# A change to a kernel

A Trainium2 kernel in Tile. Each change is traced through the code before it is run; then its result is given, and at the end why.

## The reference

~~~python
import jax, jax.numpy as jnp
from jax import lax
import numpy as np
D_MODEL = 1024
BATCH = 1
SEQ = 2048
DEPTH = 2
HGRN_HEADS = 4
HGRN_KEY = 128
HGRN_VAL = 128
HGRN_KW = HGRN_HEADS * HGRN_KEY
HGRN_VW = HGRN_HEADS * HGRN_VAL
HGRN_CHUNK = 64
POOL_WINDOWS = (2, 4, 8, 16)
POOL_GROUP = 128
POOL_WIDTH = POOL_GROUP * len(POOL_WINDOWS)
FOX_HEADS = 16
FOX_HEAD_DIM = 64
FOX_WIDTH = FOX_HEADS * FOX_HEAD_DIM
FOX_BLOCK = 128
EVEN_IN = 2 * HGRN_KW + 2 * HGRN_VW + 2 * POOL_WIDTH
EVEN_MIX = HGRN_VW + POOL_WIDTH
ODD_IN = 4 * FOX_WIDTH + FOX_HEADS
N_EVEN = (DEPTH + 1) // 2
N_ODD = DEPTH // 2
EPS = 1e-6
kernel_name = 'hybrid_hgrn2_pool_fox_adaln'
def rms_norm(x, g):
    xf = x.astype(jnp.float32)
    y = xf * lax.rsqrt(jnp.mean(xf * xf, axis=-1, keepdims=True) + EPS)
    return (y * g.astype(jnp.float32)).astype(x.dtype)
def hgrn2_chunked(q, k, v, logf):
    b_, s_, h_, kd = q.shape
    vd = v.shape[-1]
    nc = s_ // HGRN_CHUNK
    def to_chunks(t):
        return t.reshape(b_, nc, HGRN_CHUNK, h_, t.shape[-1]).transpose(1, 0, 3, 2, 4)
    causal = jnp.tril(jnp.ones((HGRN_CHUNK, HGRN_CHUNK), dtype=bool))
    def step(state, inp):
        qc, kc, vc, gc = inp
        cum = jnp.cumsum(gc, axis=2)
        diff = cum[:, :, :, None, :] - cum[:, :, None, :, :]
        decay = jnp.where(causal[:, :, None], jnp.exp(jnp.minimum(diff, 0.0)), 0.0)
        scores = jnp.einsum('bhtk,bhsk,bhtsk->bhts', qc, kc, decay)
        out = (jnp.einsum('bhts,bhsv->bhtv', scores, vc)
               + jnp.einsum('bhtk,bhkv->bhtv', qc * jnp.exp(cum), state))
        last = cum[:, :, -1:, :]
        state = (jnp.exp(last[:, :, 0, :])[..., None] * state
                 + jnp.einsum('bhsk,bhsv->bhkv', kc * jnp.exp(last - cum), vc))
        return state, out
    s0 = jnp.zeros((b_, h_, kd, vd), jnp.float32)
    _, out = lax.scan(step, s0, (to_chunks(q), to_chunks(k), to_chunks(v), to_chunks(logf)))
    return out.transpose(1, 0, 3, 2, 4).reshape(b_, s_, h_, vd)
def multiscale_pool(u):
    b_, s_, _ = u.shape
    groups = u.reshape(b_, s_, len(POOL_WINDOWS), POOL_GROUP)
    csum = jnp.cumsum(groups, axis=1)
    csum = jnp.concatenate([jnp.zeros_like(csum[:, :1]), csum], axis=1)
    pos = jnp.arange(s_)
    outs = []
    for gi, w in enumerate(POOL_WINDOWS):
        cg = csum[:, :, gi]
        lagged = jnp.concatenate([jnp.zeros((b_, w - 1, POOL_GROUP), cg.dtype), cg[:, :s_ - w + 1]], axis=1)
        count = jnp.minimum(pos + 1, w).astype(cg.dtype)[None, :, None]
        outs.append((cg[:, 1:] - lagged) / count - groups[:, :, gi])
    return jnp.stack(outs, axis=2)
def even_mixer(h, w_in, lower, onorm_g, pool_w, pool_scale, w_out):
    b_, s_, _ = h.shape
    proj = (h @ w_in).astype(jnp.float32)
    cuts = [HGRN_KW, 2 * HGRN_KW, 2 * HGRN_KW + HGRN_VW, 2 * HGRN_KW + 2 * HGRN_VW,
            2 * HGRN_KW + 2 * HGRN_VW + POOL_WIDTH]
    q, f, i, g_a, u, g_b = jnp.split(proj, cuts, axis=-1)
    lb = lower.astype(jnp.float32)
    forget = lb + (1.0 - lb) * jax.nn.sigmoid(f)
    logf = jnp.log(forget)
    key = 1.0 - forget
    kh = lambda t: t.reshape(b_, s_, HGRN_HEADS, HGRN_KEY)
    o_a = hgrn2_chunked(kh(q), kh(key), i.reshape(b_, s_, HGRN_HEADS, HGRN_VAL), kh(logf))
    o_a = rms_norm(o_a, onorm_g.reshape(HGRN_HEADS, HGRN_VAL)).reshape(b_, s_, HGRN_VW) * jax.nn.silu(g_a)
    pooled = multiscale_pool(u)
    o_b = jnp.einsum('bsgc,gcd->bsgd', pooled, pool_w.astype(jnp.float32)).reshape(b_, s_, POOL_WIDTH)
    o_b = o_b * pool_scale.astype(jnp.float32) * jax.nn.silu(g_b)
    mixed = jnp.concatenate([o_a, o_b], axis=-1).astype(h.dtype)
    return mixed @ w_out
def odd_mixer(h, w_in, b_f, qnorm_g, knorm_g, w_out):
    b_, s_, _ = h.shape
    proj = (h @ w_in).astype(jnp.float32)
    q, k, v, g, fl = jnp.split(proj, [FOX_WIDTH, 2 * FOX_WIDTH, 3 * FOX_WIDTH, 4 * FOX_WIDTH], axis=-1)
    hd = lambda t: t.reshape(b_, s_, FOX_HEADS, FOX_HEAD_DIM)
    q = rms_norm(hd(q), qnorm_g).transpose(0, 2, 1, 3)
    k = rms_norm(hd(k), knorm_g).transpose(0, 2, 1, 3)
    v = hd(v).transpose(0, 2, 1, 3)
    logf = jax.nn.log_sigmoid(fl + b_f.astype(jnp.float32))
    cumf = jnp.cumsum(logf, axis=1).transpose(0, 2, 1)
    scale = FOX_HEAD_DIM ** -0.5
    outs = []
    for blk in range(s_ // FOX_BLOCK):
        q0 = blk * FOX_BLOCK
        q1 = q0 + FOX_BLOCK
        logits = (jnp.einsum('bhqd,bhkd->bhqk', q[:, :, q0:q1], k[:, :, :q1]) * scale
                  + cumf[:, :, q0:q1, None] - cumf[:, :, None, :q1])
        mask = jnp.arange(q0, q1)[:, None] >= jnp.arange(q1)[None, :]
        probs = jax.nn.softmax(jnp.where(mask, logits, -jnp.inf), axis=-1)
        outs.append(jnp.einsum('bhqk,bhkd->bhqd', probs, v[:, :, :q1]))
    o = jnp.concatenate(outs, axis=2).transpose(0, 2, 1, 3).reshape(b_, s_, FOX_WIDTH)
    o = o * jax.nn.silu(g)
    return o.astype(h.dtype) @ w_out
def setup_inputs(seed: int = 0) -> dict:
    key = jax.random.key(seed)
    ks = jax.random.split(key, 16)
    nrm = jax.random.normal
    f32 = jnp.float32
    return {
        'x': nrm(ks[0], (BATCH, SEQ, D_MODEL), f32),
        'c': nrm(ks[1], (BATCH, D_MODEL), f32),
        'norm_g': 1.0 + 0.05 * nrm(ks[2], (DEPTH, D_MODEL), f32),
        'ada_w': 0.5 * D_MODEL ** -0.5 * nrm(ks[3], (DEPTH, D_MODEL, 3 * D_MODEL), f32),
        'ada_b': 0.02 * nrm(ks[4], (DEPTH, 3 * D_MODEL), f32),
        'hgrn_lb': 0.1 * nrm(ks[5], (DEPTH + 1, HGRN_KW), f32),
        'even_w_in': D_MODEL ** -0.5 * nrm(ks[6], (N_EVEN, D_MODEL, EVEN_IN), f32),
        'hgrn_onorm_g': 1.0 + 0.05 * nrm(ks[7], (N_EVEN, HGRN_VW), f32),
        'pool_w': POOL_GROUP ** -0.5 * nrm(ks[8], (N_EVEN, len(POOL_WINDOWS), POOL_GROUP, POOL_GROUP), f32),
        'pool_scale': 1.0 + 0.05 * nrm(ks[9], (N_EVEN, POOL_WIDTH), f32),
        'even_w_out': EVEN_MIX ** -0.5 * nrm(ks[10], (N_EVEN, EVEN_MIX, D_MODEL), f32),
        'odd_w_in': D_MODEL ** -0.5 * nrm(ks[11], (N_ODD, D_MODEL, ODD_IN), f32),
        'fox_b_f': jax.random.uniform(ks[12], (N_ODD, FOX_HEADS), f32, 1.0, 4.0),
        'fox_qnorm_g': 1.0 + 0.05 * nrm(ks[13], (N_ODD, FOX_HEAD_DIM), f32),
        'fox_knorm_g': 1.0 + 0.05 * nrm(ks[14], (N_ODD, FOX_HEAD_DIM), f32),
        'odd_w_out': FOX_WIDTH ** -0.5 * nrm(ks[15], (N_ODD, FOX_WIDTH, D_MODEL), f32),
    }
def reference(x, c, norm_g, ada_w, ada_b, hgrn_lb, even_w_in, hgrn_onorm_g, pool_w, pool_scale,
              even_w_out, odd_w_in, fox_b_f, fox_qnorm_g, fox_knorm_g, odd_w_out):
    lower = jnp.cumsum(jax.nn.softmax(hgrn_lb.astype(jnp.float32), axis=0), axis=0)
    cond = jax.nn.silu(c)
    for l in range(DEPTH):
        mod = cond @ ada_w[l] + ada_b[l]
        shift, scale, gate = jnp.split(mod, 3, axis=-1)
        h = rms_norm(x, norm_g[l]) * (1.0 + scale[:, None, :]) + shift[:, None, :]
        j = l // 2
        if l % 2 == 0:
            y = even_mixer(h, even_w_in[j], lower[l], hgrn_onorm_g[j], pool_w[j], pool_scale[j], even_w_out[j])
        else:
            y = odd_mixer(h, odd_w_in[j], fox_b_f[j], fox_qnorm_g[j], fox_knorm_g[j], odd_w_out[j])
        x = x + gate[:, None, :] * y
    return x
_drawn_inputs = setup_inputs
def setup_inputs(seed=0):
    import zlib
    import numpy as np
    out = dict(_drawn_inputs(seed))
    spreads = {}
    factors = {'norm_g': 2.843,
     'ada_b': 3.086,
     'hgrn_lb': 7.319,
     'hgrn_onorm_g': 7.71,
     'pool_scale': 8.0,
     'fox_qnorm_g': 8.0,
     'fox_knorm_g': 8.0}
    for name, (base, spread) in spreads.items():
        noise = np.random.default_rng([zlib.crc32(name.encode()), seed]).standard_normal(out[name].shape)
        drawn = base * np.exp(spread * noise) if base else spread * noise
        out[name] = __import__('jax').numpy.asarray(drawn.astype(out[name].dtype))
    for name, factor in factors.items():
        out[name] = (out[name] * factor).astype(out[name].dtype)
    return out
~~~

## The kernel

This version passes the check below. Parts that the changes do not touch are left out, as marked.

~~~python
from contextlib import ExitStack
import concourse.bass as bass
import concourse.tile as tile
from concourse import mybir
from concourse.masks import make_identity
from concourse._compat import with_exitstack
F32 = mybir.dt.float32
F32R = mybir.dt.float32r
BF16 = mybir.dt.bfloat16
U8 = mybir.dt.uint8
AF = mybir.ActivationFunctionType
ALU = mybir.AluOpType
AX = mybir.AxisListType
PSUM = bass.MemoryType.PSUM
DRAM = bass.MemoryType.DRAM
P = 128
T = 2048
D = 1024
ND = D // P
SEG = 512
NSEG = T // SEG
NTB = SEG // P
NH = 16
HD = 64
EPS = 1e-6
NEG = -1e30
@with_exitstack
def trunk(ctx, tc, x, cvec, norm_g, ada_c, ada_w, ada_b, ada_bg, lbp, w0, w0o, w1, w1f, w1o,
          onorm, poolw, pscale, foxb, qkg, out):
    nc = tc.nc
    V, S, G = nc.vector, nc.scalar, nc.gpsimd
    def mm(*a, **k):
        return nc.tensor.matmul(*a, **k)
    def transpose(o, i):
        return nc.tensor.transpose(o, i, ident[0:i.shape[0], 0:i.shape[0]])
    E = ctx.enter_context
    cp = E(tc.tile_pool(name="cp", bufs=1))
    big = E(tc.tile_pool(name="big", bufs=2))
    wp = E(tc.tile_pool(name="wp", bufs=2))
    xp = E(tc.tile_pool(name="xp", bufs=5))
    qp = E(tc.tile_pool(name="qp", bufs=2))
    kp = E(tc.tile_pool(name="kp", bufs=2))
    tp = E(tc.tile_pool(name="tp", bufs=8))
    sp = E(tc.tile_pool(name="sp", bufs=2))
    ps = E(tc.tile_pool(name="ps", bufs=2, space=PSUM))
    dr = E(tc.tile_pool(name="dr", bufs=1, space=DRAM))
    S.preload_act_table_set("natural_log_exp_and_others")
    def small(shape, name, dt=F32):
        return sp.tile(shape, dt, name=name, tag=name)
    def tmp(name, dt=F32, shape=(P, 512)):
        return tp.tile(list(shape), dt, name=name, tag="tmp")
    def ps_misc(name):
        return ps.tile([P, 512], F32, name=name, tag="misc", bufs=1)
    def ps_pj(name):
        return ps.tile([P, 512], F32, name=name, tag="pj", bufs=2)
    def ps_st(name):
        return ps.tile([P, 512], F32, name=name, tag="st", bufs=2)
    def ps_o(name):
        return ps.tile([P, 512], F32, name=name, tag="o", bufs=1)
    def ps_mx(name):
        return ps.tile([P, 512], F32, name=name, tag="mx", bufs=2)
    def f(ap):
        return ap.bitcast(F32)
    ident = cp.tile([P, P], F32, name="ident")
    make_identity(nc, ident)
    identb = cp.tile([P, P], BF16, name="identb")
    make_identity(nc, identb)
    mq = cp.tile([P, SEG], BF16, name="mq")
    G.memset(mq, 0.0)
    G.affine_select(out=mq[:, SEG - P:], in_=mq[:, SEG - P:], pattern=[[-1, P]], compare_op=ALU.is_ge, fill=NEG,
                    base=0, channel_multiplier=1)
    mk = cp.tile([P, P], BF16, name="mk")
    G.memset(mk, 0.0)
    G.affine_select(out=mk, in_=mk, pattern=[[1, P]], compare_op=ALU.is_ge, fill=NEG,
                    base=0, channel_multiplier=-1)
    ones = cp.tile([P, P], F32, name="ones")
    V.memset(ones, 1.0 / P)
    one1 = cp.tile([P, 1], F32, name="one1")
    V.memset(one1, 1.0)
    zero1 = cp.tile([P, 1], F32, name="zero1")
    V.memset(zero1, 0.0)
    eps1 = cp.tile([P, 1], F32, name="eps1")
    V.memset(eps1, EPS)
    onesr = cp.tile([P, P], F32R, name="onesr")
# ... lines 85 to 87 left out
    NL = 7
    lmask = cp.tile([P, NL, P // 2], U8, name="lmask")
    for lv in range(NL):
        half = 1 << lv
        b = 2 * half
        mf = tmp("lmf")[:, 0:P // 2].rearrange("p (n h) -> p n h", h=half)
        G.memset(mf, 1.0)
        G.affine_select(out=mf, in_=mf, pattern=[[-b, P // b], [0, half]],
                        compare_op=ALU.is_ge, fill=0.0, base=0, channel_multiplier=1)
        G.affine_select(out=mf, in_=mf, pattern=[[b, P // b], [0, half]],
                        compare_op=ALU.is_ge, fill=0.0, base=half - 1, channel_multiplier=-1)
        V.tensor_copy(lmask[:, lv, :].rearrange("p (n h) -> p n h", h=half), mf)
    invc = cp.tile([P, 4, 16], F32, name="invc")
    io = tmp("io", mybir.dt.int32)[:, 0:16]
    G.iota(io, pattern=[[1, 16]], base=1, channel_multiplier=0)
    iof = tmp("iof")[:, 0:16]
    V.tensor_copy(iof, io)
# ... lines 105 to 108 left out
    def load_cols(*l):
        for name, ap in l:
            t = cp.tile(list(ap.shape), F32, name="c_" + name)
            nc.sync.dma_start(t, ap)
            col[name] = t
    load_cols(("cv", cvec), ("ng", norm_g), ("adab", ada_b))
    x1d = dr.tile([T, D], F32, name="x1d")
    k1d = dr.tile([NH, P, T], F32, name="k1d")
    k2d = dr.tile([NH, HD + 4, T], F32, name="k2d")
    vd = dr.tile([NH, P, T // P, P], F32, name="vd")
    cfd = dr.tile([NH, 4, T], F32, name="cfd")
    q4d = dr.tile([4, SEG], F32, name="q4d")
    gd = dr.tile([2, D], F32, name="gd")
    def rsqrt_mean(out_t, ss, n, name):
        sh = list(ss.shape)
        ms = small(sh, "ms_" + name)
        V.tensor_scalar(ms, ss, 1.0 / n, EPS, op0=ALU.mult, op1=ALU.add)
        r0 = small(sh, "r0_" + name)
        S.activation(r0, ms, AF.Ln)
        S.activation(r0, r0, AF.Exp, scale=-0.5)
        t = small(sh, "t_" + name)
        V.tensor_tensor(t, r0, r0, op=ALU.mult)
        V.tensor_tensor(t, t, ms, op=ALU.mult)
        V.tensor_scalar(t, t, -0.5, 1.5, op0=ALU.mult, op1=ALU.add)
        V.tensor_tensor(out_t, t, r0, op=ALU.mult)
    def silu_from(out_t, src, t):
        S.activation(t, src, AF.Exp, scale=-1.0)
        S.activation(t, t, AF.Ln, bias=1.0)
        S.activation(t, t, AF.Exp, scale=-1.0)
        V.tensor_tensor(out_t, src, t, op=ALU.mult)
    def split_lo(out_t, full, hi, eng=None):
        (eng or V).tensor_tensor(out_t, full, f(hi), op=ALU.subtract)
    class Steps:
        def __init__(self):
            self.q, self.n = [], 0
        def add(self, gen, n):
            self.q.append(gen)
            self.n += n
        def step(self):
            while self.q:
                try:
                    next(self.q[0])
                    self.n = max(0, self.n - 1)
                    return True
                except StopIteration:
                    self.q.pop(0)
            self.n = 0
            return False
        def drain(self):
            while self.step():
                pass
    def run(gen):
        for _ in gen:
            pass
    def weave(main, nm, fill, keep=0):
        nf = fill.n
        for i, _ in enumerate(main):
            while fill.n > keep + (nf - keep) * (nm - i - 1) / nm and fill.step():
                pass
        if not keep:
            fill.drain()
    def need(L, key, fill):
        while key not in L and fill.step():
            pass
        assert key in L, key
    def both(*l):
        gens = [[g, None] for g in l if not isinstance(g, int)]
        n = -1
        for g in l:
            if isinstance(g, int):
                gens[n][1] = g
            else:
                n += 1
        while gens:
            for e in list(gens):
                if e[1] is not None:
                    if e[1] == 0:
                        gens.remove(e)
                        continue
                    e[1] -= 1
                try:
                    next(e[0])
                except StopIteration:
                    gens.remove(e)
                    continue
                yield
    def take(g, n):
        for _ in range(n):
            next(g)
            yield
    def chain(*l):
        for g in l:
            yield from g
    NPRO = 4
# ... lines 203 to 213 left out
    def prep_w(n):
        if n >= len(wseq) or n in wready:
            return
        src = wsrc[wseq[n][0]][wseq[n][1]]
        wt = wp.tile([P, 2, ND, 256], F32R, name="wt", tag="wt")
        parts = range(4)
        if n >= len(wseq) - 8:
            parts = range(NEARLY // 2, 4) if wseq[n][0] == "e" else range(NEARLY // 2)
        for h in parts:
            sl = slice(2 * h, 2 * h + 2)
            raw = wp.tile([P, 2, 256], F32, name="raw", tag="raw", bufs=4)
            nc.sync.dma_start(raw, src[:, sl, :])
            tc.cur_priority += 80
            S.copy(wt[:, 0, sl, :], raw)
            split_lo(wt[:, 1, sl, :], raw, wt[:, 0, sl, :], G if h % 2 else V)
            tc.cur_priority -= 80
        wready[n] = wt
    def next_w(key, ahead=True):
        n = wpos[0]
        assert wseq[n] == key, (wseq[n], key)
        prep_w(n)
        if ahead:
            prep_w(n + 1)
        wpos[0] += 1
        return wready.pop(n)
    PASSES = ((0, 0), (0, 1), (1, 0))
    def proj_T(pt, wt, fo, act):
        n = 0
        for d in range(ND):
            for a, b in PASSES:
                mm(pt, wt[:, a, d, fo:fo + P], act[:, d, b, :], start=(n == 0), stop=(n == 3 * ND - 1))
                n += 1
            if d == ND // 2 - 1:
                yield
    def proj_N(pt, wt, act, tb, ds=tuple(range(ND)), first=True, last=True):
        n = 0
        for d in ds:
            for a, b in PASSES:
                mm(pt, act[:, d, b, tb * P:(tb + 1) * P], wt[:, a, d, :], start=(first and n == 0),
                   stop=(last and n == 3 * len(ds) - 1))
                n += 1
    cond = cp.tile([P, ND], F32, name="cond")
    ct = small([P, ND], "ct")
    silu_from(cond, col["cv"], ct)
    modA = [cp.tile([P, ND], F32, name=f"modA{l}") for l in range(2)]
    modB = [cp.tile([P, ND], F32, name=f"modB{l}") for l in range(2)]
    def mod_cols(l, b, pm, which, n):
        sl = slice(b, b + n)
        if which == 0:
            V.tensor_tensor(modB[l][:, sl], pm, col["adab"][:, l, sl], op=ALU.add)
        else:
            V.tensor_tensor(modA[l][:, sl], pm, col["adab"][:, l, 8 + b:8 + b + n], op=ALU.add)
            V.scalar_tensor_tensor(modA[l][:, sl], modA[l][:, sl], 1.0, col["ng"][:, l, sl],
                                   op0=ALU.add, op1=ALU.mult)
    WHO = ("GV", "PV", "GV", "PV", "GV", "VV", "VV", "VV")
    def ada_first(half, slots, between):
        pm = ps_st("pm")
        late = []
        for n in range(4):
            aw = slots[4 * half + n]
            nc.sync.dma_start(aw, ada_c[4 * half + n])
            if n == 1:
                between()
            for b in range(2):
                bs = slice(b * P, (b + 1) * P)
                who = WHO[4 * half + n][b]
                at = 4 * (n % 2) + 2 * (n // 2) + b
                o = pm[:, at:at + 1]
                if who == "P":
                    for d in range(ND):
                        mm(o, aw[:, d, bs], cond[:, d:d + 1], start=(d == 0), stop=(d == ND - 1))
                    continue
                if who == "V":
                    V.tensor_scalar(aw[:, 0, bs], aw[:, 0, bs], cond[:, 0:1], None, op0=ALU.mult)
                    for d in range(1, ND):
                        V.scalar_tensor_tensor(aw[:, 0, bs], aw[:, d, bs], cond[:, d:d + 1], aw[:, 0, bs],
                                               op0=ALU.mult, op1=ALU.add)
                else:
                    G.tensor_tensor(aw[:, :, bs], aw[:, :, bs], cond.unsqueeze(2).to_broadcast([P, ND, P]),
                                    op=ALU.mult)
                    for n2 in (4, 2, 1):
                        G.tensor_tensor(aw[:, 0:n2, bs], aw[:, 0:n2, bs], aw[:, n2:2 * n2, bs], op=ALU.add)
                late.append((n, o, aw[:, 0, bs]))
            while late and late[0][0] < n:
                mm(*late.pop(0)[1:], one1, start=True, stop=True)
        for _, o, a in late:
            mm(o, a, one1, start=True, stop=True)
        for w in range(2):
            mod_cols(0, 4 * half, pm[:, 4 * w:4 * w + 4], w, 4)
    def ada_sum(acc, aw, d):
        if d == 0:
            V.tensor_scalar(acc, aw, cond[:, 0:1], None, op0=ALU.mult)
        else:
            V.scalar_tensor_tensor(acc, aw, cond[:, d:d + 1], acc, op0=ALU.mult, op1=ALU.add)
    def gate_row(l, acc, pool):
        row = xp.tile([1, D], F32, name="grow", tag="xs")
        brow = xp.tile([1, D], F32, name="brow", tag="xs")
        nc.sync.dma_start(brow, ada_bg[l:l + 1, :])
        for c in range(2):
            sl = slice(c * 512, (c + 1) * 512)
            pg = pool("pg")
            mm(pg[0:1, :], one1, acc[:, sl], start=True, stop=True)
            V.tensor_tensor(row[:, sl], pg[0:1, :], brow[:, sl], op=ALU.add)
        nc.sync.dma_start(gd[l:l + 1, :], row)
    def ada_rest(scratch):
        sc = f(scratch).rearrange("p a b c -> p (a b c)").rearrange("p (n c) -> p n c", c=D)
        slot = 0
        for part in range(3):
            acc = sc[:, part % 2]
            for d2 in range(ND // 2):
                aw = sc[:, 2 + 2 * slot:4 + 2 * slot]
                slot = (slot + 1) % 3
                nc.sync.dma_start(aw, ada_w[part, :, 2 * d2:2 * d2 + 2])
                for k in range(2):
                    ada_sum(acc, aw[:, k], 2 * d2 + k)
                yield
            if part == 0:
                gate_row(0, acc, ps_st)
            else:
                pm = ps_st("pm1")
                for b in range(8):
                    mm(pm[:, b:b + 1], acc[:, b * P:(b + 1) * P], one1, start=True, stop=True)
                mod_cols(1, 0, pm[:, 0:8], part - 1, 8)
            yield
    def ada_gate1():
        acc = xp.tile([P, D], F32, name="aacc", tag="xs")
        for d in range(ND):
            aw = xp.tile([P, D], F32, name="aw", tag="xs")
            nc.sync.dma_start(aw, ada_w[3, :, d])
            ada_sum(acc, aw, d)
            yield
        gate_row(1, acc, ps_pj)
        yield
    def norm_rows(xr, xt, stat=None):
        if stat is None:
            ss = small([P, 1], "ss")
            junk = tmp("junk", BF16, (P, D))
            S.activation(junk, xt, AF.Square, accum_out=ss)
            stat = norm_stat(ss, "")
        r0, t = stat
        V.tensor_scalar(xr, xt, r0, t, op0=ALU.mult, op1=ALU.mult)
    def norm_stat(ss, tag):
# ... lines 356 to 360 left out
        if tag:
            r0, t = [sp.tile([P, 1], F32, name=n + tag, tag=n + tag, bufs=1) for n in ("r0_x", "t_x")]
        else:
            r0, t = small([P, 1], "r0_x"), small([P, 1], "t_x")
        S.activation(r0, ss, AF.Ln, scale=1.0 / D, bias=eps1)
        V.tensor_scalar(ms, ss, 1.0 / D, EPS, op0=ALU.mult, op1=ALU.add)
        S.activation(r0, r0, AF.Exp, scale=-0.5)
        V.scalar_tensor_tensor(t, r0, ms, r0, op0=ALU.mult, op1=ALU.mult)
        V.tensor_scalar(t, t, -0.5, 1.5, op0=ALU.mult, op1=ALU.add)
        return r0, t
    def norm_T(l, xr, tb, act, half, dve=True):
        hf = xr.rearrange("p (d t) -> p d t", t=P)
        pt = ps_mx("ptr")
        for q in range(4):
            d = 4 * half + q
            transpose(pt[:, q * P:(q + 1) * P], xr[:, d * P:(d + 1) * P])
        for q in range(4):
            d = 4 * half + q
            if q % 2 and dve:
                V.tensor_scalar(hf[:, d, :], pt[:, q * P:(q + 1) * P], modA[l][:, d:d + 1],
                                modB[l][:, d:d + 1], op0=ALU.mult, op1=ALU.add)
            else:
                S.activation(hf[:, d, :], pt[:, q * P:(q + 1) * P], AF.Identity,
                             scale=modA[l][:, d:d + 1], bias=modB[l][:, d:d + 1])
        ds = slice(4 * half, 4 * half + 4)
        hi = act[:, ds, 0, tb * P:(tb + 1) * P]
        if dve is not False:
            V.tensor_copy(hi, hf[:, ds])
        else:
            S.copy(hi, hf[:, ds])
        split_lo(act[:, ds, 1, tb * P:(tb + 1) * P], hf[:, ds], hi)
    st0 = cp.tile([P, 4, P], F32, name="st0")
    V.memset(st0, 0.0)
    ucar = cp.tile([P, 4, 16], F32, name="ucar")
    V.memset(ucar, 0.0)
    def ch(ap):
        return ap.rearrange("p (c t) -> p c t", t=P)
    def hgrn_qf(s, h):
        L = seg0[s]
# ... lines 400 to 402 left out
        qT = qp.tile([P, SEG], F32, name="qT", tag="qa")
# ... lines 404 to 408 left out
        S.activation(e1, pf, AF.Exp, scale=-1.0)
        S.activation(e2, pf, AF.Exp)
        S.activation(e1, e1, AF.Ln, bias=1.0)
        S.activation(e2, e2, AF.Ln, bias=1.0)
        S.activation(e1, e1, AF.Exp, scale=-1.0)
        kT = qp.tile([P, SEG], F32, name="kT", tag="qb")
        S.activation(kT, e2, AF.Exp, scale=-1.0)
        V.tensor_scalar(kT, kT, oml[:, h:h + 1], None, op0=ALU.mult)
        S.activation(e1, e1, AF.Ln, scale=oml[:, h:h + 1], bias=lb[:, h:h + 1])
        cT = kp.tile([P, SEG], F32, name="cT", tag="k1c")
# ... lines 419 to 423 left out
    def hgrn_v(s, hp):
        L = seg0[s]
        wt, act = next_w(("a", II[hp])), L["act"]
        vn = kp.tile([P, NTB, 256], F32, name="vn", tag="vc", bufs=3)
        for t2 in range(NTB // 2):
            pv = ps_pj("pv")
            for j in range(2):
                proj_N(pv[:, j * 256:(j + 1) * 256], wt, act, 2 * t2 + j)
                yield
            S.copy(vn[:, 2 * t2:2 * t2 + 2, :], pv.rearrange("p (t c) -> p t c", c=256))
        L["v", hp] = vn
    def gates(L, key, name, wkey):
        wt, act = next_w(wkey), L["act"]
        sgs = []
        for j in range(2):
            pg = ps_pj("pgt")
            yield from proj_T(pg, wt, j * P, act)
            sg = qp.tile([P, SEG], F32, name=name, tag="sg", bufs=4)
            silu_from(sg, pg, tmp("sgt"))
            sgs.append(sg)
            yield
        L[key] = sgs
    def hgrn_core(s, h, fill):
        L = seg0[s]
# ... lines 448 to 452 left out
        A = tmp("A")
# ... lines 454 to 469 left out
        def score(lv, Dt):
            half = 1 << lv
            M = P - half
# ... lines 473 to 512 left out
        for c in range(NTB):
            dst = st0[:, h, :] if c == NTB - 1 else sts[:, (c + 1) * P:(c + 2) * P]
            V.scalar_tensor_tensor(dst, sts[:, c * P:(c + 1) * P], el[:, c:c + 1], pu[:, c * P:(c + 1) * P],
                                   op0=ALU.mult, op1=ALU.add)
        yield
        po = ps_o("po")
        for c in range(NTB):
            sl = slice(c * P, (c + 1) * P)
            mm(po[:, sl], vn[:, c, hv:hv + P], A[:, sl], start=True, stop=False)
            mm(po[:, sl], sts[:, sl], qe[:, sl], start=False, stop=True)
        sq = tmp("sq")
        S.activation(sq, po, AF.Square)
        yield
        pm = ps_misc("pms")
        mm(pm, ones, sq, start=True, stop=True)
        rs = tmp("rsv")
        S.activation(rs, pm, AF.Ln, bias=eps1)
        S.activation(rs, rs, AF.Exp, scale=-0.5)
        og = tmp("og")
        V.scalar_tensor_tensor(og, po, col["onorm"][:, h:h + 1], rs, op0=ALU.mult, op1=ALU.mult)
        G.tensor_tensor(og, og, sg, op=ALU.mult)
        need(L, "mix", fill)
        mix = L["mix"]
        S.copy(mix[:, h, 0, :], og)
        split_lo(mix[:, h, 1, :], og, mix[:, h, 0, :])
        yield
    NCORE = 13
    def pool_u(s, gp):
        L = seg0[s]
        wt, act = next_w(("a", UU[gp])), L["act"]
        us = xp.tile([P, 2, SEG], F32, name="pooled", tag="xs")
        for j in range(2):
# ... lines 545 to 547 left out
            U = xp.tile([P, D], F32, name="U", tag="xs")[:, 0:SEG + 16]
            V.tensor_copy(U[:, 0:16], ucar[:, g, :])
            S.copy(U[:, 16:], pu)
            tc.cur_priority += 60
            V.tensor_copy(ucar[:, g, :], U[:, SEG:SEG + 16])
            cur = U
            for lv in range(g + 1):
                sh = 1 << lv
                lo = 2 * sh - 1
                nx = xp.tile([P, D], F32, name="psum2", tag="xs")[:, 0:SEG + 16]
# ... lines 558 to 567 left out
    def pool_out(s, gp):
        L = seg0[s]
        mix = L["mix"]
        for j in range(2):
            g = 2 * gp + j
            pw = sp.tile([P, P], F32, name="pw", tag="pw")
            nc.sync.dma_start(pw, poolw[:, g, :])
            pb = ps_misc("pb")
            mm(pb, pw, L["u", gp][:, j, :], start=True, stop=True)
            ob = tmp("ob")
            V.scalar_tensor_tensor(ob, pb, col["pscale"][:, g:g + 1], L["gb", gp][j], op0=ALU.mult, op1=ALU.mult)
            S.copy(mix[:, 4 + g, 0, :], ob)
            split_lo(mix[:, 4 + g, 1, :], ob, mix[:, 4 + g, 0, :])
            yield
    seg0 = [dict() for _ in range(NSEG)]
    II, GA, QF, UU, GB = (0, 4), (2, 6), (1, 3, 5, 8), (7, 10), (9, 11)
    def rows0(s, tb):
        xt = xp.tile([P, D], F32, name="xt", tag="xs")
        nc.sync.dma_start(xt, x[s * SEG + tb * P:s * SEG + (tb + 1) * P, :])
        norm_rows(xt, xt)
        return xt
    def pre0(s):
        L = seg0[s]
        xs = [rows0(s, 0)]
        yield
        xs.append(rows0(s, 1))
        yield
        L["act"] = big.tile([P, ND, 2, SEG], F32R, name="h0", tag="act")
        v = hgrn_v(s, 0)
        for tb in range(NTB):
            for half in range(2):
                norm_T(0, xs[tb], tb, L["act"], half)
                yield
            if tb + 2 < NTB:
                xs.append(rows0(s, tb + 2))
            if tb:
                next(v)
                yield
        yield from pre0_proj(s, v)
    def pre0_proj(s, v=None):
        L = seg0[s]
        if v is not None:
            yield from v
        yield from hgrn_qf(s, 0)
        if v is None:
            yield from hgrn_v(s, 0)
        yield from gates(L, ("ga", 0), "sga", ("a", GA[0]))
        yield from hgrn_qf(s, 1)
    NPRE = 10 + 4 + 4 + 4 + 4
    def start():
        L = seg0[0]
        scratch = big.tile([P, ND, 2, SEG], F32R, name="ada0", tag="act")
        more = wp.tile([P, 2, ND, 256], F32R, name="ada1", tag="wt")
        four = f(scratch).rearrange("p a b c -> p (a b c)").rearrange("p (n d c) -> p n d c", n=4, c=256)
        slots = [four[:, n] for n in range(4)] + [f(more)[:, n] for n in range(2)] + [four[:, n] for n in range(2)]
        xs = [rows0(0, tb) for tb in range(NTB)]
        L["act"] = big.tile([P, ND, 2, SEG], F32R, name="h0", tag="act")
        for half in range(2):
            ada_first(half, slots, (lambda: prep_w(0)) if half else (lambda: None))
            for tb in range(NTB):
                norm_T(0, xs[tb], tb, L["act"], half, dve=False)
        constants()
        rest, pre = ada_rest(scratch), pre0_proj(0)
        run(both(take(pre, 8), rest, 8))
        return both(pre, rest)
    def layer0(s, before, rest):
        L = seg0[s]
        fill = Steps()
        if before is not None:
            fill.add(before, 16)
        def alloc_mix():
            L["mix"] = big.tile([P, ND, 2, SEG], F32R, name="mix", tag="act")
            yield
        if s == 0:
            fill.add(rest, 15)
            fill.add(alloc_mix(), 0)
            fill.add(hgrn_v(s, 1), 4)
            fill.add(hgrn_qf(s, 2), 4)
        else:
            fill.add(alloc_mix(), 0)
            fill.add(hgrn_v(s, 1), 4)
            fill.add(hgrn_qf(s, 2), 4)
        fill.add(gates(L, ("ga", 1), "sga", ("a", GA[1])), 4)
        fill.add(pool_u(s, 0), 4)
        fill.add(hgrn_qf(s, 3), 4)
        fill.add(gates(L, ("gb", 0), "sgb", ("a", GB[0])), 4)
        fill.add(pool_u(s, 1), 4)
        fill.add(pool_out(s, 0), 2)
# ... lines 656 to 658 left out
        def cores():
            for h in range(4):
                for key in (("qkc", h), ("v", h // 2), ("ga", h // 2)):
                    need(L, key, fill)
                yield from hgrn_core(s, h, fill)
                L["cores"] = h + 1
        weave(cores(), 4 * NCORE, fill)
    def load_gate(l, wi):
        gt = small([P, 256], "gate")
        nc.sync.dma_start(gt, gd[l:l + 1, wi * 256:(wi + 1) * 256].to_broadcast([P, 256]))
        return gt
    def out_first(s):
        L = seg0[s]
        xs = L["x"] = []
        for tb in range(NTB):
            xt = xp.tile([P, D], F32, name="xo", tag="xs")
            nc.sync.dma_start(xt, x[s * SEG + tb * P:s * SEG + (tb + 1) * P, :])
            xs.append((xt, small([P, 4], f"ss{tb}")))
        wt = next_w(("b", 0))
        L["py"] = wt, [(ps_pj if tb < 2 else ps_mx)("py")[:, 0:256] for tb in range(NTB)]
        for tb in range(NTB):
            assert L["cores"] >= 3
            proj_N(L["py"][1][tb], wt, L["mix"], tb, (4, 5, 6, 7, 0, 1, 2), last=False)
            yield
    def out_proj0(s):
        L = seg0[s]
        mix, xs = L["mix"], L["x"]
        def end(py, wi, tb, gt):
            xt, ss = xs[tb]
            sl = slice(wi * 256, (wi + 1) * 256)
            yt = tmp("yt")[:, 0:256]
            V.tensor_tensor(yt, py, gt, op=ALU.mult)
            V.tensor_tensor(xt[:, sl], xt[:, sl], yt, op=ALU.add)
            S.activation(yt, xt[:, sl], AF.Square, accum_out=ss[:, wi:wi + 1])
        wt, pys = L["py"]
        gt = load_gate(0, 0)
        for tb in range(NTB):
            proj_N(pys[tb], wt, mix, tb, (3,), first=False)
            end(pys[tb], 0, tb, gt)
        wt = next_w(("b", 1))
        gt = load_gate(0, 1)
        for t2 in range(NTB // 2):
            py = ps_pj("py")
            for j in range(2):
                pj = py[:, j * 256:(j + 1) * 256]
                proj_N(pj, wt, mix, 2 * t2 + j)
                end(pj, 1, 2 * t2 + j, gt)
        gts = [load_gate(0, 2), load_gate(0, 3)]
        wts = [next_w(("b", 2)), next_w(("b", 3), ahead=False)]
        for tb in range(NTB):
            py = ps_pj("py")
            for j in range(2):
                pj = py[:, j * 256:(j + 1) * 256]
                proj_N(pj, wts[j], mix, tb)
                end(pj, 2 + j, tb, gts[j])
            xs[tb] = xs[tb][0], norm_stat(xs[tb][1], f"{tb}")
        return xs
    def out_end1(s, wi, py, xt, tb, gt, n=2):
        rows = slice(s * SEG + tb * P, s * SEG + (tb + n) * P)
        sl = slice(wi * 256, (wi + 1) * 256)
        yt = tmp("yt1", F32, (P, 2, 256))[:, 0:n]
        V.tensor_tensor(yt, py.rearrange("p (t c) -> p t c", c=256),
                        gt.unsqueeze(1).to_broadcast([P, n, 256]), op=ALU.mult)
        G.tensor_tensor(xt, xt, yt, op=ALU.add)
        nc.sync.dma_start(out[rows, sl].rearrange("(t p) c -> p t c", p=P), xt)
    def load_x1(s, wi, t2):
        rows = slice(s * SEG + 2 * t2 * P, s * SEG + (2 * t2 + 2) * P)
        xt = tmp("xo1", F32, (P, 2, 256))
        nc.sync.dma_start(xt, x1d[rows, wi * 256:(wi + 1) * 256].rearrange("(t p) c -> p t c", p=P))
        return xt
    def out_proj1(s, mix):
        for wi in range(4):
            wt = next_w(("d", wi))
            gt = load_gate(1, wi)
            for t2 in range(NTB // 2):
                xt = load_x1(s, wi, t2)
                if wi == 0 and t2 == 0:
                    pys = [ps_pj("py1") for _ in range(2)]
                    for j in range(2):
                        proj_N(pys[j][:, 0:256], wt, mix, j, tuple(range(ND - 1)), last=False)
                        yield
                    for j in range(2):
                        proj_N(pys[j][:, 0:256], wt, mix, j, (ND - 1,), first=False)
                        out_end1(s, wi, pys[j][:, 0:256], xt[:, j:j + 1, :], j, gt, 1)
                    continue
# ... lines 744 to 748 left out
    NEARLY = 6
    def out_most(s, L):
        mix = L["mix"]
        acc = L["acc"] = f(big.tile([P, 4, NTB, 256], F32R, name="acc", tag="act"))
# ... lines 753 to 768 left out
    def out_last(s, L):
        for wi in range(4):
            wt = next_w(("e", wi))
            gt = load_gate(1, wi)
            for t2 in range(NTB // 2):
                py = ps_pj("py1")
                for j in range(2):
                    proj_N(py[:, j * 256:(j + 1) * 256], wt, L["mix"], 2 * t2 + j, tuple(range(NEARLY, ND)))
                out_end1(s, wi, py, L["acc"][:, wi, 2 * t2:2 * t2 + 2, :], 2 * t2, gt)
    fcar = cp.tile([NH, 1], F32, name="fcar")
# ... lines 779 to 789 left out
        S.activation(a, a, AF.Exp, scale=-1.0)
        S.activation(a, a, AF.Ln, bias=1.0)
# ... lines 792 to 803 left out
    def qk_pair(s, pair, wkey):
        L = seg1[s]
        wt, act = next_w(wkey), L["act"]
        qk = xp.tile([P, NTB, 256], F32, name="qk", tag="xs")
# ... lines 808 to 823 left out
    def v_quad(s, quad, wkey):
        L = seg1[s]
        wt, act = next_w(wkey), L["act"]
        vcs = [kp.tile([P, NTB, 2, P], F32R, name="Vc", tag="vc", bufs=3) for _ in range(2)]
        for t2 in range(NTB // 2):
            pv = ps_pj("pv1")
            for j in range(2):
                proj_N(pv[:, j * 256:(j + 1) * 256], wt, act, 2 * t2 + j)
                yield
            v4 = pv.rearrange("p (t h c) -> p t h c", h=4, c=HD)
            for pj in range(2):
                src = v4[:, :, 2 * pj:2 * pj + 2, :]
                hi = vcs[pj][:, 2 * t2:2 * t2 + 2, :, 0:HD]
                S.copy(hi, src)
                split_lo(vcs[pj][:, 2 * t2:2 * t2 + 2, :, HD:P], src, hi)
        for pj in range(2):
            L["v", 2 * quad + pj] = vcs[pj]
            if s < NSEG - 1:
                for j in range(2):
                    nc.sync.dma_start(vd[4 * quad + 2 * pj + j, :, s * NTB:(s + 1) * NTB, :], f(vcs[pj][:, :, j, :]))
    def quad_fill(s, j):
        yield from qk_pair(s, 2 * j + 1, ("c", 4 * j + 2))
        yield from gates(seg1[s], ("g", j), "sg1", ("c", 4 * j + 3))
        if j < 3:
            yield from qk_pair(s, 2 * j + 2, ("c", 4 * j + 4))
            yield from v_quad(s, j + 1, ("c", 4 * j + 5))
    def prep(s, h):
        L = seg1[s]
# ... lines 852 to 854 left out
        for tb in range(NTB):
            transpose(pt[:, tb * P:(tb + 1) * P], qk[:, tb, j * P:(j + 1) * P])
        lo, up = slice(0, HD), slice(HD, P)
        g = col["qkg"]
        Q1 = qp.tile([P, SEG], F32R, name="Q1", tag="qa")
        Q3 = qp.tile([P, SEG], F32R, name="Q3", tag="qb")
        K1 = kp.tile([P, SEG], F32R, name="K1", tag="k1c")
        K2 = kp.tile([P, SEG], F32R, name="K2", tag="k2c")
        S.activation(Q1[lo], pt[lo], AF.Copy, scale=g[lo])
        S.activation(K1[up], pt[up], AF.Copy, scale=g[up])
        V.scalar_tensor_tensor(Q1[up], pt[lo], g[lo], f(Q1[lo]), op0=ALU.mult, op1=ALU.subtract)
        V.scalar_tensor_tensor(K1[lo], pt[up], g[up], f(K1[up]), op0=ALU.mult, op1=ALU.subtract)
        S.copy(Q3[lo], f(Q1[lo]))
        S.copy(K2[lo], f(K1[up]))
        nc.sync.dma_start(f(Q3[HD:HD + 4]), q4d)
        nc.sync.dma_start(f(K2[HD:HD + 4]), cfd[h, :, s * SEG:(s + 1) * SEG])
        if s < NSEG - 1:
            nc.sync.dma_start(k1d[h, :, s * SEG:(s + 1) * SEG], f(K1))
            nc.sync.dma_start(k2d[h, :, s * SEG:(s + 1) * SEG], f(K2[0:HD + 4]))
        L["ops", h] = (Q1, Q3, K1, K2)
    def old_k2(h, c):
        K2 = kp.tile([P, SEG], F32R, name="K2o", tag="k2o", bufs=3)
        nc.sync.dma_start(f(K2[0:HD + 4]), k2d[h, :, c * SEG:(c + 1) * SEG])
        return K2
    def max_pass(s, h):
        _, Q3, _, K2 = seg1[s]["ops", h]
        mxs = small([P, NTB, NSEG], "mxs")
        for c in range(s + 1):
            kc = K2 if c == s else old_k2(h, c)
            for i in range(NTB):
                n = SEG if c < s else (i + 1) * P
                pm = ps_mx("pmx")
                mm(pm[:, 0:n], Q3[0:HD + 4, i * P:(i + 1) * P], kc[0:HD + 4, 0:n], start=True, stop=True)
                if c < s:
                    V.tensor_reduce(mxs[:, i, c:c + 1], pm[:, 0:n], axis=AX.X, op=ALU.max)
                else:
                    V.tensor_tensor_reduce(pm[:, 0:n], pm[:, 0:n], mq[:, SEG - n:], 1.0, NEG, op0=ALU.add,
                                           op1=ALU.max, accum_out=mxs[:, i, c:c + 1])
# ... lines 893 to 904 left out
        mr = sp.tile([2 * NTB, P], F32R, name="mr", tag="mr", bufs=1)
        V.tensor_copy(mr, pt[0:2 * NTB, 0:P])
        nc.sync.dma_start(f(Q3[HD + 2:HD + 4].rearrange("a (b t) -> a b t", t=P)), f(mr))
    def attend(s, h):
        L = seg1[s]
        Q1, Q3, K1, K2 = L["ops", h]
        pair, j = h // 2, h % 2
        vc = L["v", pair]
        la = kp.tile([P, SEG], F32, name="la", tag="la", bufs=1)
        po = ps_o("pov")
        nkb = NTB * (s + 1)
        kb = 0
        todo = []
        def values(b, q0, kb, vv, ph, pl):
            end = kb == nkb - 1
            if end:
                mm(po[0:HD, q0:], vv[:, b, 0:HD], pl[:, q0:], start=False, stop=False)
            mm(po[:, q0:], vv[:, b, :], ph[:, q0:], start=(kb == 0), stop=end)
            if not end:
                mm(po[0:HD, q0:], vv[:, b, 0:HD], pl[:, q0:], start=False, stop=False)
        for c in range(s + 1):
            if c < s:
                k1 = kp.tile([P, SEG], F32R, name="K1o", tag="k1o", bufs=2)
                nc.sync.dma_start(f(k1), k1d[h, :, c * SEG:(c + 1) * SEG])
                k2 = old_k2(h, c)
                vv = kp.tile([P, NTB, P], F32R, name="Vo", tag="vo", bufs=2)
                nc.sync.dma_start(f(vv), vd[h, :, c * NTB:(c + 1) * NTB, :])
            else:
                k1, k2, vv = K1, K2, vc[:, :, j, :]
            for b in range(NTB):
                q0 = 0 if c < s else b * P
                ks = slice(b * P, (b + 1) * P)
                st = ps_st("pst")
                mm(st[:, q0:], k1[:, ks], Q1[:, q0:], start=True, stop=False)
                mm(st[:, q0:], k2[0:HD + 4, ks], Q3[0:HD + 4, q0:], start=False, stop=(c < s))
                if c == s:
                    mm(st[:, q0:q0 + P], identb, mk, start=False, stop=True)
                p = la if kb == 0 and s == 0 else tmp("p")
                S.activation(p[:, q0:], st[:, q0:], AF.Exp)
                ph = tmp("ph", F32R)
                S.activation(ph[:, q0:], st[:, q0:], AF.Exp)
                pl = tmp("pl", F32R)
                split_lo(pl[:, q0:], p[:, q0:], ph[:, q0:])
                if kb == 0:
                    first = p
                elif kb == 1 and s > 0:
                    G.tensor_tensor(la, first, p, op=ALU.add)
                else:
                    G.tensor_tensor(la[:, q0:], la[:, q0:], p[:, q0:], op=ALU.add)
                todo.append((b, q0, kb, vv, ph, pl))
                if len(todo) > LAG:
                    values(*todo.pop(0))
                kb += 1
                yield
        for t in todo:
            values(*t)
        if j == 0:
            L["u", pair] = xp.tile([P, 2, SEG], F32, name="u", tag="xs")
        u = L["u", pair][:, 0, :]
        lo_ = tmp("lo_")
        S.copy(lo_[0:HD], po[HD:P])
        V.tensor_tensor(u[j * HD:(j + 1) * HD], po[0:HD], lo_[0:HD], op=ALU.add)
        lh, ll = tmp("lh", F32R), tmp("ll", F32R)
        S.copy(lh, la)
        split_lo(ll, la, lh)
        L["l", h] = (lh, ll)
    def finish(s, h):
        L = seg1[s]
# ... lines 973 to 975 left out
        for part in range(2):
            mm(pL, onesr, L["l", h][part], start=(part == 0), stop=(part == 1))
        rows = slice(j * HD, (j + 1) * HD)
        S.activation(rl[rows], pL[rows], AF.Ln)
        S.activation(rl[rows], rl[rows], AF.Exp, scale=-1.0)
        if j == 0:
            return
        mix = L["mix"]
        V.tensor_tensor(u, u, rl, op=ALU.mult)
        V.tensor_tensor(u, u, L["g", pair // 2][pair % 2], op=ALU.mult)
        S.copy(mix[:, pair, 0, :], u)
        split_lo(mix[:, pair, 1, :], u, mix[:, pair, 0, :])
    LAG = 2
    def quad_attention(s, quad, fill):
        L = seg1[s]
        nb = NTB * (s + 1)
        for h in range(4 * quad, 4 * quad + 4):
            nxt = max_pass(s, h + 1) if h + 1 < NH else iter(())
            next(nxt, None)
            need(L, ("v", h // 2), fill)
# ... lines 996 to 1009 left out
    def layer1(s, xs):
        L = seg1[s]
        act = L["act"] = big.tile([P, ND, 2, SEG], F32R, name="h1", tag="act")
        for tb in range(NTB):
            nc.sync.dma_start(x1d[s * SEG + tb * P:s * SEG + (tb + 1) * P, :], xs[tb][0])
            xr = xp.tile([P, D], F32, name="xr", tag="xs")
            norm_rows(xr, *xs[tb])
            for half in range(2):
                norm_T(1, xr, tb, act, half, dve=None)
        run(qk_pair(s, 0, ("c", 0)))
        forget_rows(s, act)
# ... lines 1021 to 1029 left out
        L["mix"] = big.tile([P, ND, 2, SEG], F32R, name="o1", tag="act")
        for quad in range(4):
            fill = Steps()
            more = quad == 3 and s + 1 < NSEG
            if more:
                pre = pre0(s + 1)
                fill.add(take(pre, 2), 2)
            n = 16 if quad < 3 else 8
            if s == 0 and quad == 1:
                fill.add(both(quad_fill(s, quad), ada_gate1()), n + 9)
            else:
                fill.add(quad_fill(s, quad), n)
            if more:
                fill.add(pre, NPRE - 2)
            elif quad == 3:
                fill.add(out_most(s, L), 16)
            weave(quad_attention(s, quad, fill), 16 * (s + 1), fill, keep=4 if more else 0)
        finish(s, NH - 1)
        fill.drain()
        return L
    lb = cp.tile([P, 4], F32, name="lb")
    oml = cp.tile([P, 4], F32, name="oml")
    fb = cp.tile([NH, 1], F32, name="fb")
    wf = cp.tile([P, ND, 48], F32R, name="wf")
    def constants():
        load_cols(("lbp", lbp), ("onorm", onorm), ("pscale", pscale), ("qkg", qkg))
        lm = small([P, 4], "lm")
        V.tensor_reduce(lm, col["lbp"], axis=AX.X, op=ALU.max)
        le = small([P, 4, 3], "le")
        V.tensor_tensor(le, col["lbp"], lm.unsqueeze(2).to_broadcast([P, 4, 3]), op=ALU.subtract)
        S.activation(le, le, AF.Exp)
        V.tensor_reduce(lm, le, axis=AX.X, op=ALU.add)
        V.reciprocal(lm, lm)
        V.tensor_tensor(lb, le[:, :, 0], lm, op=ALU.mult)
        V.tensor_scalar(oml, lb, -1.0, 1.0, op0=ALU.mult, op1=ALU.add)
        nc.sync.dma_start(fb, foxb)
        V.tensor_scalar(col["qkg"][0:HD], col["qkg"][0:HD], HD ** -0.5, None, op0=ALU.mult)
        o1 = tmp("o1")
        V.memset(o1, 1.0)
        z1 = tmp("z1")
        V.memset(z1, 0.0)
        nc.sync.dma_start(q4d[0:2, :], o1[0:2])
        nc.sync.dma_start(q4d[2:4, :], z1[0:2])
        for s in range(NSEG):
            nc.sync.dma_start(cfd[:, 2, s * SEG:(s + 1) * SEG], o1[0:NH])
            nc.sync.dma_start(cfd[:, 3, s * SEG:(s + 1) * SEG], o1[0:NH])
        wfr = tmp("wfr", F32, (P, ND, NH))
        nc.sync.dma_start(wfr, w1f)
        V.tensor_copy(wf[:, :, 0:NH], wfr)
        V.tensor_copy(wf[:, :, NH:32], z1[:, 0:P].rearrange("p (d c) -> p d c", d=ND))
        split_lo(wf[:, :, 32:48], wfr, wf[:, :, 0:NH])
    rest = start()
    before = None
    for s in range(NSEG):
        layer0(s, before, rest)
        L = layer1(s, out_proj0(s))
        before = out_proj1(s, L["mix"])
# ... lines 1087 to 1089 left out
    def tiles(w, order):
        w = np.asarray(w)
        w = w.reshape(ND, P, w.shape[1])
        return np.stack([np.concatenate([w[:, :, a:b] for a, b in cols], axis=2).transpose(1, 0, 2)
                         for cols in order])
    def cols(v, n):
        v = np.asarray(v)
        return v.reshape(n, P).T
# ... lines 1098 to 1129 left out
def kernel(**inputs):
# ... lines 1131 to 1137 left out
    for name, a in _lay(inputs).items():
        a = _np.ascontiguousarray(a)
        arrays[f"in_{name}_dram"] = a
        args.append(nc.dram_tensor(f"in_{name}_dram", a.shape, _mybir.dt.from_np(a.dtype), kind="ExternalInput").ap())
    args.append(nc.dram_tensor("out_0_dram", (T, D), _mybir.dt.from_np(_np.dtype("float32")), kind="ExternalOutput").ap())
# ... lines 1143 to 1147 left out
~~~

## The check

Each version is built for the chip and then run in the instruction-level simulator with its race detector on. The run must end, and the outputs must be finite and agree with the reference within bounds. A version can fail by a data race, a semaphore race, a deadlock, NaN or inf, wrong values, a read of memory that it has not written, or a refusal by the build. The simulator fills memory that was never written with NaN and refuses most reads of bytes that still belong to an earlier tile. Tile gives a tile its slot at its first write; tiles of one tag take their slots in the order in which the code first writes them, while other ready work may be reordered; a deadlock over slots is found when the kernel is built. The race detector takes semaphore waits and drains, with what follows from them, as order. Queue order serves between TensorE's matmuls and transposes, except in the row-tile case below; on another engine it does not order a compute instruction's write after an earlier compute instruction's read, whatever the distance. It also counts as data races, when nothing orders them, two engines on one PSUM bank and 32-partition quadrant, reads included; two matmuls from different row tiles of one tiling mode into one bank and quadrant; and two Pool instructions in which different Q7 cores both read or both write the same 16 partitions, the cores being counted from each operand's start partition. A wait on an engine's compute instruction covers its earlier compute instructions. Most reads of SBUF or PSUM bytes last written under another tensor's name are refused, padding included.

## Change 1, to the kernel above

~~~diff
--- before.py
+++ after.py
@@ -625,7 +625,7 @@
         for half in range(2):
             ada_first(half, slots, (lambda: prep_w(0)) if half else (lambda: None))
             for tb in range(NTB):
-                norm_T(0, xs[tb], tb, L["act"], half, dve=False)
+                norm_T(0, xs[tb], tb, L["act"], half, dve=True if half else False)
         constants()
         rest, pre = ada_rest(scratch), pre0_proj(0)
         run(both(take(pre, 8), rest, 8))
@@ -936,13 +936,16 @@
                 ks = slice(b * P, (b + 1) * P)
                 st = ps_st("pst")
                 mm(st[:, q0:], k1[:, ks], Q1[:, q0:], start=True, stop=False)
-                mm(st[:, q0:], k2[0:HD + 4, ks], Q3[0:HD + 4, q0:], start=False, stop=(c < s))
-                if c == s:
-                    mm(st[:, q0:q0 + P], identb, mk, start=False, stop=True)
+                mm(st[:, q0:], k2[0:HD + 4, ks], Q3[0:HD + 4, q0:], start=False, stop=True)
                 p = la if kb == 0 and s == 0 else tmp("p")
                 S.activation(p[:, q0:], st[:, q0:], AF.Exp)
                 ph = tmp("ph", F32R)
-                S.activation(ph[:, q0:], st[:, q0:], AF.Exp)
+                if c == s:
+                    G.affine_select(out=p[:, q0:q0 + P], in_=p[:, q0:q0 + P], pattern=[[1, P]], compare_op=ALU.is_ge,
+                                    fill=0.0, base=0, channel_multiplier=-1)
+                    S.copy(ph[:, q0:], p[:, q0:])
+                else:
+                    S.activation(ph[:, q0:], st[:, q0:], AF.Exp)
                 pl = tmp("pl", F32R)
                 split_lo(pl[:, q0:], p[:, q0:], ph[:, q0:])
                 if kb == 0:
~~~

### Trace

1. Hunks in order.
 - Hunk 1, `start()`: `norm_T` gets `dve=True` for half 1 and `False` for half 0. This touches the `ptr` tile (tag "mx"), `hf` (a view of `xs[tb]`), and `act` plane 0.
 - Hunk 2a, `attend`: the `identb`/`mk` matmul that added NEG into `st[:, q0:q0+P]` is gone. The Q3 matmul now always has `stop=True`.
 - Hunk 2b: `p` is computed by Exp over unmasked logits. For `c == s`, a Pool `affine_select` zeroes part of `p[:, q0:q0+P]` in place, and `ph` becomes `S.copy` of `p`.

2. Hunk 1. With `dve=True` and q = 1, 3, `V.tensor_scalar(hf[:, d, :], pt[:, q*P:...])` reads the PSUM bank that ScalarE reads for q = 0, 2. Does this collide? The Trainium skill's PSUM page makes two engines on one bank and quadrant a collision, reads included. Both reads here are of one tile, `pt`, and Tile orders same-bank pairs of two engines within a tensor. `pre0` already takes this branch through the default. The operands are one PSUM input and two [P,1] fp32 scalars, which is legal. `V.tensor_copy(hi, hf[:, ds])` then replaces `S.copy`, with the same rounding to F32R. `modA[0][:, 4:8]` is written by `ada_first(1)` before its use. This hunk closes.

3. Accumulation group in `st`. For s=0, b=0: q0=0, K1·Q1 with start, then K2·Q3 with stop, over columns 0:512. For b=3: q0=384, columns 384:512. Both matmuls cover the same columns, so the sum is complete without the third. `mk` becomes unread, which does no harm.

4. Select geometry. `st` has the key on partitions and the query on columns. The pattern `[[1, P]]` with `channel_multiplier=-1` and base 0 gives column − partition ≥ 0, so query ≥ key is kept and the rest takes 0.0. Over b=0, 1, 3 the diagonal block starts at q0 = 0, 128, 384. Later columns are all causal. For c<s there is no mask. The geometry matches the removed `mk`.

5. Order and legality of the select. `p` is SBUF fp32, from `tmp` or `la`, so Pool does not touch PSUM. Exp writes `p[:, q0:]`, Pool rewrites 128 columns, then ScalarE copies `p[:, q0:]` to `ph`. These are dependencies on one tile, for which Tile makes waits. The in-place operand uses the same partitions for input and output, so no Q7 core crosses. The later `G.tensor_tensor(la...)` also works on matching partitions. For kb=0, s=0, `p` is `la`, which is masked before the b=1 addition.

6. Slots. Before and after, one iteration takes `p`, `ph` and `pl` from "tmp" (8 buffers), first written in that order. LAG=2 keeps `ph`/`pl` alive as before. The new reader of `p` precedes `split_lo`, which already read it. No slot cycle appears.

7. Values before the select. Is Exp bounded for key > query? `max_pass` adds `mq` for the current segment (`V.tensor_tensor_reduce(... mq[:, SEG-n:] ... op1=ALU.max`), so the recorded maximum covers only causal keys. The lines turning `mxs` into `mr` are partly left out, but `mr` goes into `Q3[HD+2:HD+4]` against K2's rows of ones, so the maximum of causal keys is what shifts each query. Future keys are not bounded by it.

8. Sizes. Both norm gains are about 8, HD is 64, and the query gain takes 1/8. One logit is a sum of 64 terms 8·8·z·z'/8, with deviation about 8·8 = 64. For s=0, b=0, query 0, the only causal key is key 0. The other 127 keys differ from it by a deviation near 90, and their maximum sits near +170 above a typical logit. The forget term `-cumf_k` rises for later keys and adds to it. fp32 exp overflows above about 88.7. Over 16 heads and the early query rows of each block, exponents over 89 are certain.

9. Consequence. `S.activation(p[:, q0:], st[:, q0:], AF.Exp)` writes +inf to the lower triangle of `p`. Formerly NEG was added first and Exp gave 0. The select replaces those elements with 0.0, so if it is a true selection, `ph`, `pl` and `la` stay finite; if it multiplies by a mask, inf·0 gives NaN. The Trainium skill does not say which. In either case an inf is the result of an instruction on the way, from the first head of segment 0.

10. Weighing. Races, slots, group flags and mask direction close. The remaining fault is the overflow in the first diagonal block, present on every schedule. It fails where non-finite intermediates count; only a check blind to values overwritten by the select would let it through. The forecast is inf on the way, at the Exp into `p`.

Verdict before the run: it produces NaN or inf (chance of passing: 21 in 100).

### Result

The version produced NaN or inf.

~~~text
NonfiniteError: dt.float32@pst_3334_set:[[512, 128], [1, 512]]_acted has 247 nonfinite elements, 0.37689208984375%
~~~

## Trying a fix

Steps 7 to 9 found this fault. The message's `pst_3334_set`, `[512, 128], [1, 512]`, `acted`, is the Exp reading a `pst` tile; 247 of 65536 elements is its 0.37689%. A cap on the diagonal block before Exp suffices, since the recorded maximum bounds only causal logits.

~~~diff
--- before.py
+++ after.py
@@ -938,4 +938,6 @@
                 mm(st[:, q0:], k1[:, ks], Q1[:, q0:], start=True, stop=False)
                 mm(st[:, q0:], k2[0:HD + 4, ks], Q3[0:HD + 4, q0:], start=False, stop=True)
+                if c == s:
+                    V.tensor_scalar(st[:, q0:q0 + P], st[:, q0:q0 + P], 40.0, None, op0=ALU.min)
                 p = la if kb == 0 and s == 0 else tmp("p")
                 S.activation(p[:, q0:], st[:, q0:], AF.Exp)
~~~

Causal logits are shifted by their maximum to about zero or below, so a cap of 40 leaves them alone; future keys give at most exp(40), near 2.4e17, and the select replaces it with 0.0. Columns past the block are causal. The added VectorE access to `st` lies between the matmuls and Exp on one tile, so Tile orders it, and no slot is added. The remaining risks are `ALU.min`, not used elsewhere in print, and the select itself, first judged now. Chance of passing: 90 in 100.

The patched version passed the check.

The run confirms that the cap stops the overflow and that the select then gives right values; the patched version was not run on a chip. The patch cures the fault and keeps both hunks. It adds a VectorE instruction between the matmuls and Exp on each diagonal block. "Causal logits are shifted by their maximum" rests partly on left-out lines. No other printed place needs the cap.

## Why change 1 failed

The rule comes from the check: the output of an activation such as this Exp must be finite on the way too, even where a later select overwrites it. Before the change, `mm(st[:, q0:q0 + P], identb, mk, start=False, stop=True)` added -1e30 wherever key > query, so Exp gave 0 there. Chip harm is unclear: if `affine_select` truly selects, its zeros replace the infs before `ph`, `pl` and `la` use them.

The trace in hindsight. The forecast was right, and for the true cause. Step 7 decided it, with step 8's sizes: 8·√64 = 64 and 64·√2 ≈ 90.

Step 6 is false for one trip of each head in segment 0: "one iteration takes `p`, `ph` and `pl` from "tmp"". At `kb == 0`, `s == 0`, `p` is `la` from tag "la", so two tiles are taken. The outcome is unaffected.

Step 9's "from the first head of segment 0" was a guess, since the message names no head or segment. Step 7 rested on left-out lines for the path from `mxs` to `mr`. The first result settles that overflow occurs at Exp. The pass shows the select right on finite inputs; what it does with an inf stays open. The hunk 1 `dve` change of step 2 and the mask direction of step 4 also stand in the patched version.

To carry over. When a causal mask moves from before an exponential to after it, check whether the subtracted maximum also bounds the masked entries. If it covers only causal keys, size the masked logits against fp32 exp's limit of about 88.7, and where they can pass it, cap them or keep the mask before the exponential.
